# A change to a kernel

A Trainium2 kernel in Tile. Each change is traced through the code before it is run; then its result is given, and at the end why.

## The inputs

From the reference program:

~~~python
D_MODEL = 1024
BATCH = 1
SEQ = 2048
DEPTH = 1
D_MIX = D_MODEL
DN_WIDTH = D_MIX // 2
DN_HEADS = 4
DN_HEAD_DIM = DN_WIDTH // DN_HEADS
CONV_K = 4
DN_CHUNK = 64
SGU_WIDTH = D_MIX - DN_WIDTH
SGU_GROUPS = 4
SGU_GROUP_DIM = SGU_WIDTH // SGU_GROUPS
SGU_CHUNK = 128
IN_COLS = 4 * DN_WIDTH + 2 * DN_HEADS + 2 * SGU_WIDTH
MOE_GROUPS = 8
EXPERTS_PER_GROUP = 8
N_EXPERTS = MOE_GROUPS * EXPERTS_PER_GROUP
TOP_K = 2
D_EXPERT = D_MODEL // 2
MOE_BLOCK = 128
DEEPNORM_ALPHA = (2.0 * DEPTH) ** 0.25
DEEPNORM_BETA = (8.0 * DEPTH) ** -0.25
LN_EPS = 1e-5
RMS_EPS = 1e-6
kernel_name = "hybrid_deltanet_sgu_hmoe_deepnorm"
_first_inputs = setup_inputs
_narrow_inputs = setup_inputs
~~~

The reference program's inputs, by name, type and shape:

~~~text
x: float32 [1, 2048, 1024]
w_in: float32 [1, 1024, 3080]
conv_w: float32 [1, 4, 1536]
a_log: float32 [1, 4]
dt_bias: float32 [1, 4]
dn_norm_w: float32 [1, 128]
sgu_ln_g: float32 [1, 512]
sgu_ln_b: float32 [1, 512]
w_spatial: float32 [1, 4, 128, 128]
b_spatial: float32 [1, 4, 128]
w_out: float32 [1, 1024, 1024]
ln1_g: float32 [1, 1024]
ln1_b: float32 [1, 1024]
w_router_group: float32 [1, 1024, 8]
b_router_group: float32 [1, 8]
w_router_expert: float32 [1, 1024, 64]
b_router_expert: float32 [1, 64]
w_gate: float32 [1, 64, 1024, 512]
w_up: float32 [1, 64, 1024, 512]
w_down: float32 [1, 64, 512, 1024]
ln2_g: float32 [1, 1024]
ln2_b: float32 [1, 1024]
~~~

## The kernel

This version passes the check below. Parts that the changes do not touch are left out, as marked.

~~~python
import math
from contextlib import ExitStack
import numpy as np
import concourse.bass as bass
import concourse.tile as tile
from concourse import mybir
from concourse.masks import make_identity
F32 = mybir.dt.float32
FR = mybir.dt.float32r
BF = mybir.dt.bfloat16
I32 = mybir.dt.int32
U32 = mybir.dt.uint32
AF = mybir.ActivationFunctionType
OP = mybir.AluOpType
AX = mybir.AxisListType
PSUM = bass.MemoryType.PSUM
P = 128
D = 1024
S = 2048
NT = S // P
CH = 512
NCH = S // CH
TPC = CH // P
H = 4
KD = D // P
NE = 64
DE = 512
ALPHA = 2.0 ** 0.25
LN_EPS = 1e-5
RMS_EPS = 1e-6
ORDER = [g * 8 + j for j in range(8) for g in range(8)]
SENT = 4096
def bc(ap, shape):
    return ap.to_broadcast(shape)
def chain(*gens):
    for g in gens:
        yield from g
class Threads:
    def __init__(self):
        self.t = 0.0
        self.side = []
    def add(self, gen, prio, delay=0):
        s = [prio, self.t + delay, gen, True]
        self.side.append(s)
        self.side.sort(key=lambda x: x[0])
        return s
    def step(self, s):
        r = next(s[2], None)
        if r is None:
            s[3] = False
            self.side.remove(s)
            return
        pe, lat = r
        self.t = max(self.t, s[1]) + pe
        s[1] = self.t + lat
    def ready(self):
        for s in self.side:
            if s[1] <= self.t:
                return s
        return None
    def main(self, gen):
        for pe in gen:
            self.t += pe
            s = self.ready()
            n = 0
            while s is not None and n < 2:
                self.step(s)
                n += 1
                s = self.ready()
    def finish(self, *streams):
        self.until(lambda: not any(s[3] for s in (streams or self.side)))
    def until(self, cond):
        while not cond():
            s = self.ready()
            if s is None:
                s = min(self.side, key=lambda x: x[1])
            self.step(s)
class K:
    def __init__(self, tc, ins, out, scr):
        self.tc, self.nc, self.i, self.out, self.scr = tc, tc.nc, ins, out, scr
    def split(self, hi, lo, src):
        nc = self.nc
        nc.scalar.activation(hi, src, AF.Copy)
        nc.vector.tensor_tensor(lo, src, hi.bitcast(F32), OP.subtract)
    def mm3(self, out, xh, xl, wh, wl, start, stop):
        nc = self.nc
        nc.tensor.matmul(out, xh, wh, start=start, stop=False)
        nc.tensor.matmul(out, xh, wl, start=False, stop=False)
        nc.tensor.matmul(out, xl, wh, start=False, stop=stop)
    def consts(self, pool):
        nc = self.nc
        self.ident = pool.tile([P, P], F32, name="ident")
        make_identity(nc, self.ident)
        self.half = pool.tile([P, 16], F32, name="half")
        nc.vector.memset(self.half, -0.5)
    def rpow(self, out, in_, w):
        self.nc.gpsimd.tensor_tensor(out, in_, self.half[:, :w], OP.pow)
    def mixer(self, base, keep, moe_load):
        tc, nc, I = self.tc, self.nc, self.i
        ident = self.ident
        hb = [P, H, P]
        CB = 16
        NB = P // CB
        W = TPC * H
        sh = [P, TPC, H]
        WP = 1040
        right = ExitStack()
        left = ExitStack()
        def pool(ctx, name, bufs, side, space=None):
            kw = {"space": space} if space is not None else {}
            return ctx.enter_context(tc.tile_pool(name=name, bufs=bufs, side=side, reuse_waits="tile", **kw))
# ... lines 112 to 121 left out
        def prefill():
            if prefills:
                dst, src = prefills.pop()
                nc.sync.dma_start(dst.rearrange("p (a b) -> p a b", b=512), src)
        def mask(m):
            return bc(m.unsqueeze(1), hb)
        def rows(v):
            return bc(v.unsqueeze(2), hb)
        class Feed:
            def __init__(f, wp, pieces, parts, depth=2, ahead=2, width=WP):
                f.parts, f.width = parts, width
                f.wp, f.src, f.raw, f.out, f.depth, f.ahead = wp, list(pieces), [], [], depth, ahead
                f.next_load = f.next_split = f.next_get = 0
                f.limit = len(f.src)
            def load(f):
                while f.next_load < len(f.src) and f.next_load < f.next_split + f.depth:
                    ap, n, width, dst = f.src[f.next_load]
                    r = f.wp.tile([P, f.width], F32, tag="raw", bufs=f.depth, name="wr")
                    rv = r[:, :n * width].rearrange("p (k n) -> p k n", k=n)
                    nc.sync.dma_start(rv, ap)
                    f.raw.append(rv)
                    f.next_load += 1
            def split(f):
                ap, n, width, dst = f.src[f.next_split]
                if dst is None:
                    hi = f.wp.tile([P, f.width], FR, tag="hi", bufs=f.parts, name="whi")[:, :n * width].rearrange("p (k n) -> p k n", k=n)
                    lo = f.wp.tile([P, f.width], FR, tag="lo", bufs=f.parts, name="wlo")[:, :n * width].rearrange("p (k n) -> p k n", k=n)
                else:
                    hi, lo = dst()
                f.load()
                self.split(hi, lo, f.raw.pop(0))
                f.out.append((hi, lo))
                f.next_split += 1
                f.load()
            def get(f):
                f.next_get += 1
                while f.next_split < min(f.limit, f.next_get + f.ahead):
                    f.split()
                return f.out.pop(0)
        GV = [(0, 4), (4, 4)]
        def xtile():
            return (xp.tile([P, 2, CH], FR, tag="xh", name="xh"), xp.tile([P, 2, CH], FR, tag="xl", name="xl"))
        def pieces(c):
            xq = [(I["xT"][c, :, 2 * q:2 * q + 2, :], 2, CH, xtile) for q in range(4)]
            wv = [(I["w_v"][0, :, k:k + n, :], n, 260, None) for k, n in GV]
            pcs = [xq[0], wv[0], xq[1], xq[2], wv[1], xq[3]]
            pcs += [(I["w_v"][1, :, k:k + n, :], n, 260, None) for k, n in GV]
            pcs += [(I["w_q"][16 + h], KD, P, None) for h in range(H)]
            pcs += [(I["w_q"][m], KD, P, None) for m in range(16)]
            return pcs
        feed = Feed(wp, [p for c in range(NCH) for p in pieces(c)], 3)
# ... lines 173 to 175 left out
        ones = cp.tile([P, P], F32, name="ones")
        nc.vector.memset(ones, 1.0)
        tri = cp.tile([P, P], F32, name="tri")
        nc.gpsimd.affine_select(tri, ones, pattern=[[1, P]], compare_op=OP.is_ge, fill=0.0,
                                base=0, channel_multiplier=-1)
        gts = cp.tile([P, P], F32, name="gts")
        nc.gpsimd.affine_select(gts, ones, pattern=[[-1, P]], compare_op=OP.is_gt, fill=0.0,
                                base=0, channel_multiplier=1)
        convw = cp.tile([P, 12, 4], F32, name="convw")
        nc.sync.dma_start(convw, I["conv_w"])
        alog = cp.tile([P, H], F32, name="alog")
        nc.sync.dma_start(alog, I["a_log"].partition_broadcast(P))
        dtb = cp.tile([P, H], F32, name="dtb")
        nc.sync.dma_start(dtb, I["dt_b"].partition_broadcast(P))
        sgg = cp.tile([P, H], F32, name="sgg")
        nc.sync.dma_start(sgg, I["sgu_g"])
        sgb = cp.tile([P, H], F32, name="sgb")
        nc.sync.dma_start(sgb, I["sgu_b"])
        dnw = cp.tile([P, 1], F32, name="dnw")
        nc.sync.dma_start(dnw, I["dn_w"])
        wsT = cp.tile(hb, F32, name="wsT")
        nc.sync.dma_start(wsT, I["w_sp"])
        cst = cp.tile(hb, F32, name="cst")
        nc.sync.dma_start(cst.rearrange("p g t -> p (g t)"), I["b_sp"].partition_broadcast(P))
        zero = cp.tile([P, 512], F32, name="zero")
        fill = cp.tile([P, 512], I32, name="fill")
        blk = {P: ones}
        bm = {}
        id16 = cp.tile([P, CB, CB], F32, name="id16")
        hpos = cp.tile([P, 16], F32, name="hpos")
        carry = cp.tile([P, 12, 3], F32, name="carry")
        St = [sp.tile(hb, F32, name=f"S{z}", bufs=1) for z in range(2)]
        def setup():
# ... lines 209 to 215 left out
            for b in (16, 32, 64):
                t = cp.tile([P, P], F32, name=f"blk{b}")
# ... lines 218 to 224 left out
            for b in (16, 32, 64):
                t = cp.tile([P, P], F32, name=f"bm{b}")
# ... lines 227 to 232 left out
        def setup_cst():
            pr = psd.tile([P, 512], F32, tag="dn", name="prs")
            nc.tensor.matmul(pr, ones, wsT.rearrange("p g t -> p (g t)"), start=True, stop=True)
            for g in range(H):
                nc.vector.scalar_tensor_tensor(cst[:, g, :], pr[:, g * P:(g + 1) * P], sgb[:, g:g + 1], cst[:, g, :],
                                               OP.mult, OP.add)
# ... lines 239 to 246 left out
        def four(lhsT, rhs, name):
            p = psd.tile(hb, F32, tag="dn", name=name)
            for h in range(H):
                nc.tensor.matmul(p[:, h, :], lhsT(h), rhs(h), start=True, stop=True)
            return p
        def tfour(src, name):
            p = psd.tile(hb, F32, tag="dn", name=name)
            for h in range(H):
                nc.tensor.transpose(p[:, h, :], src(h), ident)
            return p
        def sumsq(pt, out4):
            sq = tp.tile(hb, F32, tag="ta", bufs=5, name="sq")
            nc.scalar.activation(sq, pt, AF.Square)
            nc.vector.tensor_reduce(out4, sq, AX.X, OP.add)
        class O:
            pass
        def xsl(t, k, s):
            return t[k // 2][:, k % 2, s]
        def xpiece(o, q):
            while len(o.xh) <= q:
                h, l = o.feed.get()
                o.xh.append(h), o.xl.append(l)
        def tokmajor(o, width, fin):
            ps = [psb.tile([P, 512], F32, tag="big", name="pz") for _ in range(TPC)]
# ... lines 271 to 281 left out
        def chmajor(o, fin, last=False):
# ... lines 283 to 286 left out
            ps = psb.tile([P, 512], F32, tag="big", name="pm")
# ... lines 288 to 294 left out
        def conv(o, m, out):
            def fin(ps):
                pj = bp.tile([P, CH + 3], F32, tag="pj", name="pj")
                nc.gpsimd.tensor_copy(pj[:, :3], carry[:, m, :])
                nc.scalar.activation(pj[:, 3:], ps, AF.Copy)
                nc.scalar.activation(out, ps, AF.Copy, scale=convw[:, m, 3:4])
                nc.gpsimd.tensor_copy(carry[:, m, :], pj[:, CH:])
                for j in range(3):
                    nc.vector.scalar_tensor_tensor(out, pj[:, j:j + CH], convw[:, m, j:j + 1], out, OP.mult, OP.add)
                o.late = lambda: nc.scalar.activation(out, out, AF.Silu)
            return chmajor(o, fin)
        def start(c):
            o = O()
            o.c = c
            o.xh, o.xl, o.late, o.feed = [], [], None, feed
            feed.limit = (c + 1) * 28
            return o
        def main_a(o, prev, side, done):
            if prev is not None:
                done(prev.vp)
            o.ba = sp.tile([P, TPC, 8], F32, tag="ba", name="ba", bufs=1)
            o.vg = [bp.tile([P, 512], F32, tag="kv", name="vg", bufs=5) for _ in range(TPC)]
            def fin0(t, ps):
                nc.vector.tensor_copy(o.ba[:, t, :], ps[:, :8])
                nc.scalar.activation(o.vg[t][:, :252], ps[:, 8:260], AF.Gelu_apprx_tanh)
            def fin1(t, ps):
                nc.scalar.activation(o.vg[t][:, 252:], ps[:, :260], AF.Gelu_apprx_tanh)
            def finu(h):
                return lambda ps: nc.scalar.activation(o.uT[:, h, :], ps, AF.Gelu_apprx_tanh)
# ... lines 324 to 330 left out
            o.uT = bp.tile([P, H, CH], F32, tag="G", name="uT", bufs=1)
# ... lines 332 to 336 left out
        def main_b(o, prev, side, done):
# ... lines 338 to 340 left out
            for h in range(H):
# ... lines 342 to 344 left out
                ks.append(bp.tile([P, CH], F32, tag="kv", name="kT", bufs=5))
# ... lines 346 to 350 left out
            for h in range(H):
# ... lines 352 to 354 left out
                v = bp.tile([P, CH], F32, tag="kv", name="vT", bufs=5)
# ... lines 356 to 359 left out
            o.qT = [fp.tile([P, CH], F32, tag="qT", name="qT") for _ in range(H)]
# ... lines 361 to 366 left out
            o.zT = fp.tile([P, H, CH], F32, tag="zT", name="zT", bufs=1)
            def finz(h):
                def f(ps):
                    nc.scalar.activation(o.zT[:, h, :], ps, AF.Silu)
                    nc.vector.tensor_scalar(o.zT[:, h, :], o.zT[:, h, :], dnw, None, op0=OP.mult)
                return f
# ... lines 373 to 375 left out
        def gate_norm(o):
            o.mv, o.rs = [], []
            for t in range(TPC):
                mv = sp.tile([P, H, 2], F32, tag="mv", bufs=4, name="mv")
                for g in range(H):
                    st = sp.tile([P, 6], F32, tag="st", name="st")
                    nc.vector.bn_stats(st, o.vg[t][:, g * P:(g + 1) * P])
                    nc.vector.bn_aggr(mv[:, g, :], st)
                rs = sp.tile([P, H], F32, tag="rs", bufs=4, name="rs")
# ... lines 385 to 394 left out
        def gating(o):
            for t in range(TPC):
                pm = four(lambda g: o.vg[t][:, g * P:(g + 1) * P], lambda g: wsT[:, g, :], "pmx")
                yt = tp.tile(hb, F32, tag="ta", bufs=5, name="yts")
                for g in range(H):
                    nc.vector.scalar_tensor_tensor(yt[:, g, :], pm[:, g, :], sgg[:, g:g + 1], cst[:, g, :], OP.mult, OP.add)
                nc.vector.tensor_tensor(yt, yt, o.uT[:, :, t * P:(t + 1) * P], OP.mult)
                yield 870, 3000
                nc.sync.dma_start(self.scr["yT"][o.c, :, 4:8, t * P:(t + 1) * P], yt)
        def gates(o):
            ba = o.ba
            g3 = sp.tile(sh, F32, tag="g3", name="g3", bufs=1)
            ab = sp.tile(sh, F32, tag="gab", name="gab", bufs=1)
            mx = sp.tile(sh, F32, tag="gmx", name="gmx", bufs=1)
            be = sp.tile(sh, F32, tag="be", name="be", bufs=1)
            bsq = o.bsq = sp.tile(sh, F32, tag="bsq", name="bsq", bufs=1)
# ... lines 411 to 423 left out
            pg = psd.tile([P, 512], F32, tag="dn", name="pg")
# ... lines 425 to 427 left out
            o.eg = sp.tile([P, 3, TPC, H], F32, tag="eg", name="eg")
# ... lines 429 to 431 left out
            for t in range(TPC):
                gm = tp.tile(hb, F32, tag="ta", bufs=5, name="gm")
# ... lines 434 to 436 left out
            for t in range(TPC):
                pd = psd.tile([P, 512], F32, tag="dn", name="pd")
                nc.tensor.matmul(pd, gts, gms[t].rearrange("p h i -> p (h i)"), start=True, stop=True)
                d = fp.tile(hb, F32, tag="dec", name="dec")
# ... lines 441 to 445 left out
        def blocks(d):
            return d.rearrange("w b r s -> (b r) w s")
        def after(s):
            while s[3]:
                yield 0, 500
        def ktrans(o, ks):
            o.kt = [fp.tile(hb, F32, tag="kt", name="kt") for _ in range(TPC)]
            rk = o.rk = sp.tile(sh, F32, tag="rk", name="rk", bufs=1)
            for t in range(TPC):
                pt = tfour(lambda h: ks[h][:, t * P:(t + 1) * P], "ptk")
                nc.scalar.activation(o.kt[t], pt, AF.Copy)
                sumsq(pt, rk[:, t, :])
                yield 440, 500
        def kprep(o):
            o.ktT = []
            G = o.G = bp.tile([P, TPC, H, P], F32, tag="G", name="G", bufs=1)
            Gc = sp.tile([P, W, CB], F32, tag="Gc", name="Gc", bufs=1)
# ... lines 463 to 472 left out
            for t in range(TPC):
                p2 = tfour(lambda h: o.kt[t][:, h, :], "p2")
                kT = fp.tile(hb, F32, tag="ktT", name="ktT")
# ... lines 476 to 478 left out
            for t in range(TPC):
# ... lines 480 to 482 left out
                gd = tp.tile(hb, F32, tag="ta", bufs=5, name="gd")
# ... lines 484 to 488 left out
            L = sp.tile([P, CB, CB], F32, tag="L", name="L", bufs=1)
            nc.sync.dma_start(L, self.scr["blk"][0].rearrange("w b r s -> (w b) r s"))
            o.L = L
        def merge(o):
            yield 0, 5000
            Tt = sp.tile([P, CB, CB], F32, tag="Tt", name="Tt", bufs=1)
            nc.vector.tensor_copy(Tt, id16)
            pr = sp.tile([P, CB, CB], F32, tag="pr", name="pr", bufs=1)
# ... lines 497 to 500 left out
            Ti = sp.tile([P, CB, CB], F32, tag="Ti", name="Ti", bufs=1)
# ... lines 502 to 507 left out
            for z in range(2):
                d = sp.tile([P, W, CB], F32, tag=f"xy{z}", name=f"xy{z}", bufs=1)
# ... lines 510 to 513 left out
            def expand(t):
                XY = []
                for z in range(2):
                    m = bp.tile(hb, F32, tag="XY"[z], name="XY"[z])
                    for h in range(H):
                        nc.vector.tensor_tensor(m[:, h, :].rearrange("p (b s) -> p b s", s=CB),
                                                bc(XYc[z][:, t * H + h, :].unsqueeze(1), [P, NB, CB]),
                                                blk[CB].rearrange("p (b s) -> p b s", s=CB), OP.mult)
                    XY.append(m)
                return XY
            def bmask(t, b):
                B = bp.tile(hb, F32, tag="B", name="B")
                nc.gpsimd.tensor_tensor(B, o.G[:, t], mask(bm[b]), OP.mult)
                return B
            def q(B, X):
                p1 = four(lambda h: B[:, h, :], lambda h: X[:, h, :], "pq")
                Q = bp.tile(hb, F32, tag="Q", name="Q")
                nc.scalar.activation(Q, p1, AF.Copy)
                return Q
            def xq(X, Y, Q):
                p2 = four(lambda h: Y[:, h, :], lambda h: Q[:, h, :], "pxq")
                nc.vector.tensor_tensor(X, X, p2, OP.subtract)
            def tr(X, Y):
                p3 = tfour(lambda h: X[:, h, :], "py")
                nc.scalar.activation(Y, p3, AF.Copy)
            for t in range(0, TPC, 2):
                u = (t, t + 1)
                XY = [expand(v) for v in u]
                B = [bmask(v, 16) for v in u]
                yield 0, 3000
                for b in (16, 32, 64):
                    Q = []
# ... lines 546 to 548 left out
                    if b < 64:
                        B = [bmask(v, 2 * b) for v in u]
# ... lines 551 to 557 left out
                for z in range(2):
                    T = fp.tile(hb, F32, tag="T", name="T")
                    nc.gpsimd.tensor_tensor(T, XY[z][0], o.dec[t + z], OP.mult)
                    o.T[t + z] = T
        def vprep(o, vs):
            o.vb = []
            for t in range(TPC):
                pt = tfour(lambda h: vs[h][:, t * P:(t + 1) * P], "ptv")
                v = fp.tile(hb, F32, tag="vb", name="vb")
                nc.vector.tensor_tensor(v, pt, rows(o.bsq[:, t, :]), OP.mult)
                o.vb.append(v)
                yield 440, 0
        def qprep(o):
            o.rq = rq = sp.tile([P, TPC, H], F32, tag="rq", name="rq")
            for t in range(TPC):
                pt = tfour(lambda h: o.qT[h][:, t * P:(t + 1) * P], "ptq")
                sumsq(pt, rq[:, t, :])
                yield 440, 0
            rqf = rq.rearrange("p t h -> p (t h)")
            nc.vector.tensor_scalar(rqf, rqf, RMS_EPS, float(P), op0=OP.add, op1=OP.mult)
            self.rpow(rqf, rqf, W)
            o.rq2 = sp.tile([P, TPC, H], F32, tag="rq2", name="rq2")
            nc.vector.tensor_tensor(o.rq2, rq, rq, OP.mult)
        def attn(o):
            o.at = []
            for t in range(TPC):
                tsl = slice(t * P, (t + 1) * P)
                pa = four(lambda h: o.ktT[t][:, h, :], lambda h: o.qT[h][:, tsl], "pa")
                nc.vector.tensor_tensor(o.dec[t], pa, o.dec[t], OP.mult)
                o.at.append(o.dec[t])
                yield 870, 0
        def scan(o):
            o.outs = []
            SL = 3500
            def out(t, y, ro):
                nc.vector.tensor_tensor(ro, ro, o.rq[:, t, :], OP.mult)
                nc.vector.tensor_tensor(y, y, rows(ro), OP.mult)
                yield 0, 6000
                py = tfour(lambda h: y[:, h, :], "pyt")
                yt = tp.tile(hb, F32, tag="ta", bufs=5, name="ytd")
                nc.vector.tensor_tensor(yt, py, o.zT[:, :, t * P:(t + 1) * P], OP.mult)
                yield 440, 3000
                nc.sync.dma_start(self.scr["yT"][o.c, :, 0:4, t * P:(t + 1) * P], yt)
            for t in range(TPC):
                tsl = slice(t * P, (t + 1) * P)
                S0, S1 = St[t % 2], St[(t + 1) % 2]
                pp = four(lambda h: o.ktT[t][:, h, :], lambda h: S0[:, h, :], "pp")
                R = tp.tile(hb, F32, tag="R", bufs=1, name="R")
                nc.vector.tensor_tensor(R, pp, rows(o.eg[:, 0, t, :]), OP.mult)
                nc.vector.tensor_tensor(R, o.vb[t], R, OP.subtract)
                po = four(lambda h: o.qT[h][:, tsl], lambda h: S0[:, h, :], "po")
                nc.gpsimd.tensor_tensor(o.kt[t], o.kt[t], rows(o.eg[:, 1, t, :]), OP.mult)
                yield 1740, SL
                y = tp.tile(hb, F32, tag="o", name="o")
                nc.vector.tensor_tensor(y, po, rows(o.eg[:, 0, t, :]), OP.mult)
                pv = four(lambda h: o.T[t][:, h, :], lambda h: R[:, h, :], "pv")
                V = tp.tile(hb, F32, tag="V", bufs=1, name="V")
                nc.scalar.activation(V, pv, AF.Copy)
                yield 870, SL
                pS = four(lambda h: o.kt[t][:, h, :], lambda h: V[:, h, :], "pS")
                for h in range(H):
                    nc.vector.scalar_tensor_tensor(S1[:, h, :], S0[:, h, :], o.eg[:, 2, t, h:h + 1], pS[:, h, :],
                                                   OP.mult, OP.add)
                p4 = four(lambda h: o.at[t][:, h, :], lambda h: V[:, h, :], "p4")
                nc.vector.tensor_tensor(y, y, p4, OP.add)
                ro = sp.tile([P, H], F32, tag="ro", name="ro")
# ... lines 624 to 626 left out
                self.rpow(ro, ro, H)
                o.outs.append(run.add(out(t, y, ro), 1, 5000))
                yield 1740, SL
        run = Threads()
        o = start(0)
        setup()
        prev = None
        for c in range(NCH):
            if prev is not None:
                prev.sc = run.add(chain(after(prev.mrg), after(prev.qp), attn(prev), scan(prev)), 0)
            run.main(main_a(o, prev, run.add, run.finish))
            run.main(main_b(o, prev, run.add, run.finish))
            prev, o = o, (start(c + 1) if c + 1 < NCH else None)
        run.finish(prev.mrg, prev.qp)
        run.finish()
        while prefills:
            prefill()
        left.close()
        cp2 = pool(base, "o_c", 1, "left")
        yp = pool(base, "o_y", 4, "left")
        wp2 = pool(base, "o_w", 2, "left")
        bp2 = pool(base, "o_b", 2, "left")
        sp2 = pool(base, "o_s", 1, "left")
        g1 = cp2.tile([P, D], F32, name="g1")
        nc.sync.dma_start(g1, I["ln1_g"].partition_broadcast(P))
        b1 = cp2.tile([P, D], F32, name="b1")
        nc.sync.dma_start(b1, I["ln1_b"].partition_broadcast(P))
        wr = cp2.tile([P, KD, 72], F32, name="wr")
        nc.sync.dma_start(wr, I["w_r"])
        br = cp2.tile([P, 72], F32, name="br")
        nc.sync.dma_start(br, I["b_r"].partition_broadcast(P))
        io64 = cp2.tile([P, NE], F32, name="io64")
        nc.gpsimd.iota(io64, pattern=[[1, NE]], base=0, channel_multiplier=0, allow_small_or_imprecise_dtypes=True)
        tok = cp2.tile([P, NT], I32, name="tok")
        nc.gpsimd.iota(tok, pattern=[[P, NT]], base=0, channel_multiplier=1)
        tokm = cp2.tile([P, NT], F32, name="tokm")
        nc.gpsimd.iota(tokm, pattern=[[P, NT]], base=-SENT, channel_multiplier=1, allow_small_or_imprecise_dtypes=True)
        onesb = cp2.tile([P, P], BF, name="onesb")
        nc.vector.memset(onesb, 1.0)
        lts = cp2.tile([P, P], BF, name="lts")
        nc.gpsimd.affine_select(lts, onesb, pattern=[[1, P]], compare_op=OP.is_gt, fill=0.0,
                                base=0, channel_multiplier=-1)
        eacc = cp2.tile([P, NE], BF, name="eacc")
        nc.vector.memset(eacc, 0.0)
        scat = []
        def ytile(kp, n):
            return lambda: (yp.tile([P, 2, CH], FR, tag="yh", name="yh").rearrange("p a (b n) -> p (a b) n", n=n),
                            yp.tile([P, 2, CH], FR, tag="yl", name="yl").rearrange("p a (b n) -> p (a b) n", n=n))
        units = [(c, 0, TPC) for c in range(NCH - 1)] + [(NCH - 1, t, 2) for t in range(0, TPC, 2)]
        pcs = []
        for c, t0, nt in units:
            kp = 1024 // (nt * P)
            ysl = slice(t0 * P, (t0 + nt) * P)
            y = [(self.scr["yT"][c, :, k:k + kp, ysl], kp, nt * P, ytile(kp, nt * P)) for k in range(0, KD, kp)]
            if nt == TPC:
                w = [(I["w_out"][:, k:k + 2, z * 512:(z + 1) * 512], 2, 512, None) for z in range(2) for k in range(0, KD, 2)]
                pcs += [p for pr in zip(y, w) for p in pr] + w[4:]
            else:
                w = [(I["w_out"][:, k:k + 1, :], 1, D, None) for k in range(KD)]
                pcs += [y[0]] + w[:kp] + [y[1]] + w[kp:]
        feed = Feed(wp2, pcs, 3, width=1024)
        loads = []
        def main_c(o, side):
            c, t0, nt = o.unit
            kp, halves = 1024 // (nt * P), 1 if nt == TPC else 2
            o.xr, o.ln, o.done, yy = [], 0, 0, []
            o.st = sp2.tile([P, TPC, 2, 6], F32, tag="st", name="st2")
            def residual(t):
                if o.before is not None:
                    run.until(lambda: o.before.done > t or o.before.done == len(o.before.xr))
                tt = c * TPC + t0 + t
                o.xr.append(bp2.tile([P, D], F32, tag="xr", bufs=4, name="xr"))
                nc.sync.dma_start(o.xr[t], I["x"][tt * P:(tt + 1) * P, :])
            for z in range(0, 2, halves):
                ps = [[psb.tile([P, 512], F32, tag="big", name="po2") for _ in range(halves)] for _ in range(nt)]
                for k in range(KD):
                    if z == 0 and k % kp == 0:
                        yy.append(feed.get())
                    if halves == 2 or k % 2 == 0:
                        hi, lo = feed.get()
                    if z == 0 and 0 <= k - 4 < nt:
                        residual(k - 4)
                    for t in range(nt):
                        ts = slice(t * P, (t + 1) * P)
                        yh, yl = (v[:, k % kp, ts] for v in yy[k // kp])
                        for h in range(halves):
                            ws = (slice(None), 0, slice(h * 512, (h + 1) * 512)) if halves == 2 else (slice(None), k % 2)
                            self.mm3(ps[t][h], yh, yl, hi[ws], lo[ws], k == 0, k == KD - 1)
                        yield 650 * halves
                    if z == 1 and k < nt:
                        nc.vector.bn_stats(o.st[:, k, 0, :], o.xr[k][:, :512])
                    if loads:
                        loads.pop(0)()
                for t in range(nt):
                    for h in range(halves):
                        zz = slice((z + h) * 512, (z + h + 1) * 512)
                        nc.vector.scalar_tensor_tensor(o.xr[t][:, zz], o.xr[t][:, zz], ALPHA, ps[t][h], OP.mult, OP.add)
            side(norm(o), 1)
            bc = side(logits(o), 2, 14000)
            o.rt = side(chain(after(bc), *([after(o.before.rt)] if o.before is not None else []), route(o)), 3)
        def norm(o):
            c, t0, nt = o.unit
            mv = sp2.tile([P, TPC, 2], F32, tag="mv", name="mv2")
            rs = sp2.tile([P, 2, TPC], F32, tag="rs", name="rs2")
            for t in range(nt):
                for z in range(2):
                    if z == 1 or nt < TPC:
                        nc.vector.bn_stats(o.st[:, t, z, :], o.xr[t][:, z * 512:(z + 1) * 512])
                nc.vector.bn_aggr(mv[:, t, :], o.st[:, t])
            nc.vector.tensor_scalar(rs[:, 0, :nt], mv[:, :nt, 1], LN_EPS, None, op0=OP.add)
            self.rpow(rs[:, 0, :nt], rs[:, 0, :nt], nt)
            yield 0, 1000
            nc.vector.scalar_tensor_tensor(rs[:, 1, :nt], mv[:, :nt, 0], -1.0, rs[:, 0, :nt], OP.mult, OP.mult)
            for t in range(nt + 1):
                if t < nt:
                    nc.scalar.activation(o.xr[t], o.xr[t], AF.Identity, bias=rs[:, 1, t:t + 1], scale=rs[:, 0, t:t + 1])
                if t > 0:
                    xr = o.xr[t - 1]
                    nc.vector.tensor_tensor(xr, xr, g1, OP.mult)
                    (nc.gpsimd if t % 2 else nc.vector).tensor_tensor(xr, xr, b1, OP.add)
                    o.ln = t
                yield 0, 700
        def logits(o):
            c, t0, nt = o.unit
            t0 += c * TPC
            o.pl = psd.tile([P, TPC, 72], F32, tag="dn", name="pl")
            for t, xr in enumerate(o.xr):
                while o.ln <= t:
                    yield 0, 500
                hT = bp2.tile([P, KD, P], F32, tag="hT", name="hT")
                for z in range(2):
                    pt = tfour(lambda k: xr[:, (4 * z + k) * P:(4 * z + k + 1) * P], "pt")
                    nc.scalar.activation(hT[:, 4 * z:4 * z + 4, :], pt, AF.Copy)
                yield 880, 2500
                nc.sync.dma_start(self.scr["h"][(t0 + t) * P:(t0 + t + 1) * P, :], xr)
                o.done = t + 1
                for k in range(KD):
                    nc.tensor.matmul(o.pl[:, t, :], hT[:, k, :], wr[:, k, :], start=k == 0, stop=k == KD - 1)
                yield 1000, 0
        def route(o):
            c, t0, nt = o.unit
            lg = sp2.tile([P, TPC, 72], F32, tag="lg", name="lg")[:, :nt]
            nc.vector.tensor_tensor(lg, o.pl[:, :nt], bc(br.unsqueeze(1), [P, nt, 72]), OP.add)
            yield from self.route(c * TPC + t0, lg, sp2, psd, io64, tok, tokm, onesb, lts, eacc, scat)
        prev.sc = run.add(chain(attn(prev), scan(prev)), 0)
        before = None
        for u, unit in enumerate(units):
            o = O()
            o.unit, o.before = unit, before
            if u == 2:
                run.finish(prev.sc)
                run.finish(*prev.outs)
                right.close()
                moe_load()
                keep["ring"] = {i: [] for i in range(2)}
                loads = [lambda i=i, k=k: keep["ring"][i].append(self.load1(i, k)) for i in range(2) for k in range(12)]
            run.main(main_c(o, run.add))
            before = o
        while loads:
            loads.pop(0)()
        run.finish()
        pc = psd.tile([P, NE], F32, tag="dn", name="pc")
        nc.tensor.matmul(pc, onesb, eacc, start=True, stop=True)
# ... lines 790 to 792 left out
    def route(self, t0, lg, sp, psd, io64, tok, tokm, onesb, lts, eacc, scat):
        tc, nc = self.tc, self.nc
        T = lg.shape[1]
        def s3(n, tag, dt=F32):
            return sp.tile([P, TPC, n], dt, tag=tag, name=tag)[:, :T]
# ... lines 798 to 801 left out
        gf = s3(1, "gf")
        nc.vector.tensor_copy(gf, gi[:, :, 0:1])
        oh = s3(8, "oh")
        nc.vector.tensor_tensor(oh, bc(io64[:, 0:8].unsqueeze(1), [P, T, 8]), bc(gf, [P, T, 8]), OP.is_equal)
        ex = s3(8, "ex")
        nc.vector.tensor_tensor(ex, lg[:, :, 0:8], bc(gm[:, :, 0:1], [P, T, 8]), OP.subtract)
        nc.scalar.activation(ex, ex, AF.Exp)
        wm = s3(64, "wm")
        for t in range(T):
            nc.vector.tensor_tensor(wm[:, t, :].rearrange("p (g e) -> p g e", g=8),
                                    lg[:, t, 8:72].rearrange("p (g e) -> p g e", g=8),
                                    bc(oh[:, t, :].unsqueeze(2), [P, 8, 8]), OP.mult)
        yield 0, 1000
        wi = s3(8, "wi")
# ... lines 816 to 820 left out
        ee = s3(2, "ee")
        nc.vector.tensor_copy(ee, ei[:, :, 0:2])
        nc.vector.scalar_tensor_tensor(ee, bc(gf, [P, T, 2]), 8.0, ee, OP.mult, OP.add)
        d = s3(1, "d")
        nc.vector.tensor_tensor(d, em[:, :, 1:2], em[:, :, 0:1], OP.subtract)
        nc.scalar.activation(d, d, AF.Exp)
        E1, E2, EB = s3(64, "E1"), s3(64, "E2"), s3(64, "EB", BF)
        ib = bc(io64.unsqueeze(1), [P, T, NE])
        nc.vector.tensor_tensor(E1, ib, bc(ee[:, :, 0:1], [P, T, NE]), OP.is_equal)
        nc.vector.tensor_tensor(E2, ib, bc(ee[:, :, 1:2], [P, T, NE]), OP.is_equal)
        nc.vector.tensor_tensor(EB, E1, E2, OP.add)
        yield 0, 22000
        pp = psd.tile([P, T, NE], F32, tag="dn", name="pp2")
# ... lines 834 to 843 left out
        w2 = s3(2, "w2")
# ... lines 845 to 849 left out
        rec = sp.tile([P, TPC, 2, 4], I32, tag="rec", bufs=2, name="rec")[:, :T]
        nc.vector.tensor_copy(rec[:, :, :, 0], bc(tok[:, t0:t0 + T].unsqueeze(2), [P, T, 2]))
        nc.vector.tensor_copy(rec[:, :, :, 1].bitcast(F32), w2)
        yield 500, 0
# ... lines 854 to 858 left out
        row = sp.tile([P, TPC, 2], I32, tag="row", bufs=2, name="row")[:, :T]
# ... lines 860 to 862 left out
        nc.vector.tensor_scalar(key, po, float(P), float(NE), op0=OP.is_ge, op1=OP.mult)
# ... lines 864 to 866 left out
        tt = slice(t0, t0 + T)
        nc.vector.scalar_tensor_tensor(rec[:, :, :, 2], cf[:, :, ::-1], float(S), bc(tokm[:, tt].unsqueeze(2), [P, T, 2]), OP.mult, OP.add)
        nc.vector.tensor_scalar(rec[:, :, :, 2], rec[:, :, :, 2], SENT, None, op0=OP.add)
        nc.vector.tensor_tensor(key, cf[:, :, ::-1], bc(tokm[:, tt].unsqueeze(2), [P, T, 2]), OP.mult)
        nc.vector.tensor_scalar(rec[:, :, :, 3], key, float(SENT), None, op0=OP.add)
        for t in range(T):
            for j in range(2):
# ... lines 874 to 878 left out
                for other in scat:
                    tc.declare_no_dep(ins, other, reason="a row of the table belongs to one expert and one position")
                scat.append(ins)
    def phase3(self, ctx, keep):
        tc, nc, I = self.tc, self.nc, self.i
        cp = ctx.enter_context(tc.tile_pool(name="p3c", bufs=1))
        wp = ctx.enter_context(tc.tile_pool(name="p3w", bufs=3))
        tp = ctx.enter_context(tc.tile_pool(name="p3t", bufs=2))
        sp = ctx.enter_context(tc.tile_pool(name="p3s", bufs=4))
        ps_g = ctx.enter_context(tc.tile_pool(name="p3pg", bufs=4, space=PSUM))
        ps_d = ctx.enter_context(tc.tile_pool(name="p3pd", bufs=2, space=PSUM))
        ps_t = ctx.enter_context(tc.tile_pool(name="p3pt", bufs=2, space=PSUM))
        ident = self.ident
        slots, nb = keep["slots"], keep["nb"]
        NX = 3
        NL = 33
        NU = 6
        g2 = cp.tile([P, D], F32, name="g2")
        nc.sync.dma_start(g2, I["ln2_g"].partition_broadcast(P))
        b2 = cp.tile([P, D], F32, name="b2")
        nc.sync.dma_start(b2, I["ln2_b"].partition_broadcast(P))
        XG = [cp.tile([P, D], F32, name=f"XG{z}") for z in range(NX)]
# ... lines 901 to 904 left out
        def ioff(ap):
            return bass.IndirectOffsetOnAxis(ap=ap.bitcast(U32), axis=0)
        def gather(xg, idx):
            nc.gpsimd.indirect_dma_start(out=xg, out_offset=None, in_=self.scr["h"], in_offset=ioff(idx[:, 0:1]),
                                         bounds_check=S - 1, oob_is_err=False)
        scatters, gathers = [], []
        def order_free(ins, i, others, every):
            for j, other in others:
                if every or (i - j) % 8:
                    tc.declare_no_dep(ins, other, reason="other rows")
        def start_f(i, xg, idx):
            f = tp.tile([P, D], F32, tag="f", name="f", bufs=3)
            nc.scalar.activation(f, xg, AF.Copy, scale=ALPHA)
            if i is None or i >= 8:
                ins = nc.gpsimd.indirect_dma_start(out=f, out_offset=None, in_=sums, in_offset=ioff(idx[:, 3:4]),
                                                   bounds_check=S - 1, oob_is_err=False)
                if i is not None:
                    ins = getattr(ins, "ins", ins)
                    order_free(ins, i, scatters, False)
                    gathers.append((i, ins))
            return f
        def transp(xg):
            a = tp.tile([P, KD, P], FR, tag="xh", name="exh")
            b = tp.tile([P, KD, P], FR, tag="xl", name="exl")
            for z in range(2):
                pt = ps_t.tile([P, 4, P], F32, tag="tr", name="ept")
                for k in range(4):
                    nc.tensor.transpose(pt[:, k, :], xg[:, (4 * z + k) * P:(4 * z + k + 1) * P], ident)
                zs = slice(4 * z, 4 * z + 4)
                self.split(a[:, zs, :], b[:, zs, :], pt)
            return a, b
        def gate_up(x, ws, mid=None):
            xh, xl = x
            pg = ps_g.tile([P, DE], F32, tag="gu", name="pg3")
            pu = ps_g.tile([P, DE], F32, tag="gu", name="pu3")
            for k in range(KD):
                hi = wp.tile([P, D], FR, tag="hi", name="ehi")
                lo = wp.tile([P, D], FR, tag="lo", name="elo")
                self.split(hi, lo, ws[k])
                self.mm3(pg, xh[:, k, :], xl[:, k, :], hi[:, :DE], lo[:, :DE], k == 0, k == KD - 1)
                self.mm3(pu, xh[:, k, :], xl[:, k, :], hi[:, DE:], lo[:, DE:], k == 0, k == KD - 1)
                if k == 2 and mid is not None:
                    mid()
            sg = tp.tile([P, DE], F32, tag="sg", name="sg")
# ... lines 949 to 951 left out
        def down(sg, ws):
            pt = ps_t.tile([P, 4, P], F32, tag="tr", name="hpt")
            for k in range(4):
                nc.tensor.transpose(pt[:, k, :], sg[:, k * P:(k + 1) * P], ident)
            hT = tp.tile([P, 4, P], F32, tag="hT", name="hT3")
            nc.scalar.activation(hT, pt, AF.Copy)
            pd = [ps_d.tile([P, 512], F32, tag="dn", name="epd") for _ in range(2)]
            for k in range(4):
                for z in range(2):
                    nc.tensor.matmul(pd[z], hT[:, k, :], ws[8 + k][:, z * 512:(z + 1) * 512], start=k == 0, stop=k == 3)
            return pd
        def finish(i, pd, f, idx):
            w = idx[:, 1:2].bitcast(F32)
            st = sp.tile([P, 2, 6], F32, tag="st", name="st3")
# ... lines 966 to 969 left out
            mv = sp.tile([P, 2], F32, tag="mv", name="mv3")
            nc.vector.bn_aggr(mv, st)
            rs = sp.tile([P, 2], F32, tag="rs", name="rs3")
# ... lines 973 to 975 left out
            o = tp.tile([P, D], F32, tag="o", name="o3")
# ... lines 977 to 979 left out
            last = sp.tile([P, 1], I32, tag="last", name="last")
# ... lines 981 to 989 left out
        FI = AF.Copy
        ov = cp.tile([P, NE], F32, name="ov")
        cum = [cp.tile([P, NE], F32, name=f"cum{z}") for z in range(2)]
# ... lines 993 to 1001 left out
        nov = cp.tile([P, 1], I32, name="nov")
        nc.vector.tensor_copy(nov, src[:, NE - 1:NE])
        el = cp.tile([P, NL + 1], F32, name="el")
        bl = cp.tile([P, NL + 1], F32, name="bl")
        li = cp.tile([P, NL + 1], F32, name="li")
        nc.gpsimd.iota(li, pattern=[[1, NL + 1]], base=0, channel_multiplier=0, allow_small_or_imprecise_dtypes=True)
        for z in range(0, NL + 1, 16):
            n = min(16, NL + 1 - z)
            t = tp.tile([P, D], F32, tag="o", name="o3").rearrange("p (l e) -> p l e", e=NE)[:, :n]
# ... lines 1011 to 1016 left out
        pt64 = cp.tile([P, 1], F32, name="pt64")
        nc.gpsimd.iota(pt64, pattern=[[0, 1]], base=P * NE, channel_multiplier=NE, allow_small_or_imprecise_dtypes=True)
        nc.vector.scalar_tensor_tensor(bl, bl, float(P * NE), bc(pt64, [P, NL + 1]), OP.mult, OP.add)
        lists = [cp.tile([P, NL + 1, 13], I32, name=f"lists{z}") for z in range(2)]
        wrow = cp.tile([P, 12], F32, name="wrow")
# ... lines 1022 to 1027 left out
        tix = cp.tile([P, 2 * NU + 1, 4], I32, name="tix")
        nc.vector.memset(tix, SENT)
        def table(ix, ls):
            nc.gpsimd.indirect_dma_start(out=ix, out_offset=None, in_=self.scr["tab"], in_offset=ioff(ls[:, 12:13]),
                                         bounds_check=S * NE - 1, oob_is_err=False)
        we = I["w_e"].rearrange("e p k n -> (e p k) n")
        def load(i):
            if i < NE:
                return self.load(i)
            ws = []
            for k in range(12):
                r = self.rp.tile([P, D], F32, tag="raw", name="er")
                nc.gpsimd.indirect_dma_start(out=r, out_offset=None, in_=we, in_offset=ioff(lists[0][:, i - NE, k:k + 1]),
                                             bounds_check=NE * P * 12 - 1, oob_is_err=False)
                ws.append(r)
            return ws
        def sl(i):
            return slots[:, order[i], :] if i < NE else tix[:, i - NE, :]
        def run(lo, hi, wss):
            fs, ws = {}, dict(wss)
            def start(i):
                fs[i] = start_f(i if i < NE else None, XG[i % NX], sl(i))
# ... lines 1050 to 1056 left out
            def mid(i):
                if pend is not None:
                    finish(*pend)
                if i not in fs:
                    start(i)
# ... lines 1062 to 1090 left out
    def run(self):
        tc = self.tc
        with ExitStack() as ctx:
            cp = ctx.enter_context(tc.tile_pool(name="base", bufs=1, side="left"))
            self.consts(cp)
            keep = {"nb": cp.tile([P, NE], I32, name="nb"), "slots": cp.tile([P, NE, 4], I32, name="slots")}
# ... lines 1097 to 1103 left out
    def ring(self, ctx):
        self.rp = ctx.enter_context(self.tc.tile_pool(name="p3r", bufs=25, side="right", reuse_waits="tile"))
    def load1(self, i, k):
        r = self.rp.tile([P, D], F32, tag="raw", name="er")
        self.nc.sync.dma_start(r, self.i["w_e"][ORDER[i], :, k, :])
        return r
    def load(self, i):
        return [self.load1(i, k) for k in range(12)]
# ... lines 1112 to 1137 left out
_IN_ORDER = ["x", "xT", "w_q", "w_v", "conv_w", "w_sp", "b_sp", "sgu_g", "sgu_b", "dn_w", "a_log", "dt_b", "w_out",
             "ln1_g", "ln1_b", "ln2_g", "ln2_b", "w_r", "b_r", "w_e"]
def kernel(**inputs):
# ... lines 1141 to 1144 left out
    ins = {k: nc.dram_tensor("in_" + k, v.shape, F32, kind="ExternalInput").ap() for k, v in arrays.items()}
    out = nc.dram_tensor("out_0", (2 * S, D), F32, kind="ExternalOutput").ap()
# ... lines 1147 to 1155 left out
~~~

## The check

Each version is built for the chip and then run in the instruction-level simulator with its race detector on. The run must end, and the outputs must be finite and agree with the reference within bounds. A version can fail by a data race, a semaphore race, a deadlock, NaN or inf, wrong values, a read of memory that it has not written, or a refusal by the build. The simulator fills memory that was never written with NaN and refuses most reads of bytes that still belong to an earlier tile. Tile gives a tile its slot at its first write; tiles of one tag take their slots in the order in which the code first writes them, while other ready work may be reordered; a deadlock over slots is found when the kernel is built. The race detector takes semaphore waits and drains, with what follows from them, as order. Queue order serves between TensorE's matmuls and transposes, except in the row-tile case below; on another engine it does not order a compute instruction's write after an earlier compute instruction's read, whatever the distance. It also counts as data races, when nothing orders them, two engines on one PSUM bank and 32-partition quadrant, reads included; two matmuls from different row tiles of one tiling mode into one bank and quadrant; and two Pool instructions in which different Q7 cores both read or both write the same 16 partitions, the cores being counted from each operand's start partition. A wait on an engine's compute instruction covers its earlier compute instructions. Most reads of SBUF or PSUM bytes last written under another tensor's name are refused, padding included.

## Change 1, to the kernel above

~~~diff
--- before.py
+++ after.py
@@ -684,7 +684,8 @@
             else:
                 w = [(I["w_out"][:, k:k + 1, :], 1, D, None) for k in range(KD)]
                 pcs += [y[0]] + w[:kp] + [y[1]] + w[kp:]
-        feed = Feed(wp2, pcs, 3, width=1024)
+        feed = Feed(wp2, pcs, 2, ahead=1, width=1024)
+        NXR, rows_of = 6, []
         loads = []
         def main_c(o, side):
             c, t0, nt = o.unit
@@ -692,10 +693,12 @@
             o.xr, o.ln, o.done, yy = [], 0, 0, []
             o.st = sp2.tile([P, TPC, 2, 6], F32, tag="st", name="st2")
             def residual(t):
-                if o.before is not None:
-                    run.until(lambda: o.before.done > t or o.before.done == len(o.before.xr))
+                rows_of.append((o, t))
+                if len(rows_of) > NXR:
+                    v, z = rows_of[-1 - NXR]
+                    run.until(lambda: v.done > z)
                 tt = c * TPC + t0 + t
-                o.xr.append(bp2.tile([P, D], F32, tag="xr", bufs=4, name="xr"))
+                o.xr.append(bp2.tile([P, D], F32, tag="xr", bufs=NXR, name="xr"))
                 nc.sync.dma_start(o.xr[t], I["x"][tt * P:(tt + 1) * P, :])
             for z in range(0, 2, halves):
                 ps = [[psb.tile([P, 512], F32, tag="big", name="po2") for _ in range(halves)] for _ in range(nt)]
@@ -704,8 +707,12 @@
                         yy.append(feed.get())
                     if halves == 2 or k % 2 == 0:
                         hi, lo = feed.get()
-                    if z == 0 and 0 <= k - 4 < nt:
-                        residual(k - 4)
+                    if z == 0 and k < nt:
+                        if k < 2:
+                            residual(k)
+                    if z == 0 and k >= KD - 2:
+                        for t in range(k - KD + 4, nt, 2):
+                            residual(t)
                     for t in range(nt):
                         ts = slice(t * P, (t + 1) * P)
                         yh, yl = (v[:, k % kp, ts] for v in yy[k // kp])
@@ -722,7 +729,7 @@
                         zz = slice((z + h) * 512, (z + h + 1) * 512)
                         nc.vector.scalar_tensor_tensor(o.xr[t][:, zz], o.xr[t][:, zz], ALPHA, ps[t][h], OP.mult, OP.add)
             side(norm(o), 1)
-            bc = side(logits(o), 2, 14000)
+            bc = side(logits(o), 2, 19000)
             o.rt = side(chain(after(bc), *([after(o.before.rt)] if o.before is not None else []), route(o)), 3)
         def norm(o):
             c, t0, nt = o.unit
@@ -799,12 +806,14 @@
         for t in range(T):
             nc.vector.max(gm[:, t, :], lg[:, t, 0:8])
             nc.vector.max_index(gi[:, t, :], gm[:, t, :], lg[:, t, 0:8])
+        yield 0, 500
         gf = s3(1, "gf")
         nc.vector.tensor_copy(gf, gi[:, :, 0:1])
         oh = s3(8, "oh")
         nc.vector.tensor_tensor(oh, bc(io64[:, 0:8].unsqueeze(1), [P, T, 8]), bc(gf, [P, T, 8]), OP.is_equal)
         ex = s3(8, "ex")
         nc.vector.tensor_tensor(ex, lg[:, :, 0:8], bc(gm[:, :, 0:1], [P, T, 8]), OP.subtract)
+        yield 0, 500
         nc.scalar.activation(ex, ex, AF.Exp)
         wm = s3(64, "wm")
         for t in range(T):
@@ -818,12 +827,14 @@
         for t in range(T):
             nc.vector.max(em[:, t, :], wi[:, t, :])
             nc.vector.max_index(ei[:, t, :], em[:, t, :], wi[:, t, :])
+        yield 0, 500
         ee = s3(2, "ee")
         nc.vector.tensor_copy(ee, ei[:, :, 0:2])
         nc.vector.scalar_tensor_tensor(ee, bc(gf, [P, T, 2]), 8.0, ee, OP.mult, OP.add)
         d = s3(1, "d")
         nc.vector.tensor_tensor(d, em[:, :, 1:2], em[:, :, 0:1], OP.subtract)
         nc.scalar.activation(d, d, AF.Exp)
+        yield 0, 500
         E1, E2, EB = s3(64, "E1"), s3(64, "E2"), s3(64, "EB", BF)
         ib = bc(io64.unsqueeze(1), [P, T, NE])
         nc.vector.tensor_tensor(E1, ib, bc(ee[:, :, 0:1], [P, T, NE]), OP.is_equal)
@@ -841,6 +852,7 @@
         pg = s3(1, "pg")
         nc.vector.tensor_reduce(pg, ex, AX.X, OP.add)
         nc.vector.reciprocal(pg, pg)
+        yield 500, 500
         w2 = s3(2, "w2")
         r = s3(1, "r")
         nc.vector.tensor_scalar(r, d, 1.0, None, op0=OP.add)
@@ -850,12 +862,13 @@
         rec = sp.tile([P, TPC, 2, 4], I32, tag="rec", bufs=2, name="rec")[:, :T]
         nc.vector.tensor_copy(rec[:, :, :, 0], bc(tok[:, t0:t0 + T].unsqueeze(2), [P, T, 2]))
         nc.vector.tensor_copy(rec[:, :, :, 1].bitcast(F32), w2)
-        yield 500, 0
+        yield 0, 500
         po = s3(2, "po")
         nc.vector.tensor_tensor(E1, E1, pp, OP.mult)
         nc.vector.tensor_reduce(po[:, :, 0:1], E1, AX.X, OP.add)
         nc.vector.tensor_tensor(E2, E2, pp, OP.mult)
         nc.vector.tensor_reduce(po[:, :, 1:2], E2, AX.X, OP.add)
+        yield 0, 500
         row = sp.tile([P, TPC, 2], I32, tag="row", bufs=2, name="row")[:, :T]
         rowv = s3(2, "rowv", I32)
         nc.vector.scalar_tensor_tensor(rowv, po, float(NE), ee, OP.mult, OP.add)
@@ -864,6 +877,7 @@
         nc.vector.tensor_tensor(key, key, ee, OP.add)
         nc.vector.tensor_tensor(cf[:, :, 0:1], key[:, :, 0:1], key[:, :, 1:2], OP.is_lt)
         nc.vector.tensor_scalar(cf[:, :, 1:2], cf[:, :, 0:1], -1.0, 1.0, op0=OP.mult, op1=OP.add)
+        yield 0, 500
         tt = slice(t0, t0 + T)
         nc.vector.scalar_tensor_tensor(rec[:, :, :, 2], cf[:, :, ::-1], float(S), bc(tokm[:, tt].unsqueeze(2), [P, T, 2]), OP.mult, OP.add)
         nc.vector.tensor_scalar(rec[:, :, :, 2], rec[:, :, :, 2], SENT, None, op0=OP.add)
~~~

### Trace

1. The hunks, in diff order.
   - `Feed(wp2, pcs, 2, ahead=1, width=1024)`: tags "hi" and "lo" of `wp2` go from 3 to 2 slots, and lookahead goes from 2 to 1. `NXR, rows_of = 6, []` is new.
   - `residual`: a new wait condition. Tag "xr" of `bp2` goes from 4 to 6 slots.
   - `main_c` loop: residual rows are loaded at k=0, 1 and k=6, 7 instead of k=4..7.
   - `logits` start delay goes from 14000 to 19000.
   - `route`: seven added yields, and `yield 500, 0` becomes `yield 0, 500`. They touch tags gm, gi, gf, ex, ei, d, pg, po, cf in `sp2` and the "dn" PSUM tile `pp`.

2. Feed arguments and space. The signature is `(wp, pieces, parts, depth=2, ahead=2, width)`, so parts=2, ahead=1 and depth stays 2. Each slot is 1024*4 = 4096 bytes. Removed: one "hi" and one "lo", 8192 bytes. Added: two "xr" of `[P, D]` F32, 8192 bytes. Both pools are on the left side and open together, so the net change is exactly 0.

3. Feed with two parts, full unit (nt=4, kp=2). The pieces are y0 w0 y1 w1 y2 w2 y3 w3 w4..w7. `while f.next_split < min(f.limit, f.next_get + f.ahead)`: get 1 (y0) splits y0 and w0; get 2 (w0) splits y1; get 3 (y1) splits w1; get 4 (w1) splits y2; get 5 (y2) splits w2. Does w2 take a slot still to be read? It takes w0's, whose matmuls were at k=0 and 1, while get 5 is at k=4. In the z=1 pass, get 9 (w4, k=0) splits w5 into w3's slot, and w3 was last used at z=0, k=7. Both are already read in code order.

4. Half unit (nt=2, kp=4): y0 w0 w1 w2 w3 y1 w4..w7. Get w1 at k=1 splits w2 into w0's slot; w0's matmuls were at k=0. Get w3 at k=3 splits y1, and get y1 at k=4 splits w4 into w2's slot, read at k=2. At the last unit `f.limit` stops the lookahead. No tile needs a third slot.

5. The y tiles have 4 slots in `yp`. All four of a full unit live through z=1. The next unit's y0 is split at get 12 (z=1, k=6) and takes the old y0, last read at z=1, k=1. The next y1 is split in the next unit. The raw ring: `f.load()` before the split tops it up to two, `f.raw.pop(0)` is read by `split`, and only then is another loaded. Unchanged.

6. Can the feed read `scr["yT"][3]` before it is written? Chunk 3 is written by `scan(prev)` and by gating. Its pieces are loaded at most two beyond the split, so near the end of u=2, and `run.finish(prev.sc)` with `run.finish(*prev.outs)` stands before u=2. The shorter lookahead only makes these loads later.

7. Residual rows. nt=4: k=0 gives row 0, k=1 row 1; k=6 gives `range(2, 4, 2)` = row 2; k=7 gives `range(3, 4, 2)` = row 3. nt=2: rows 0 and 1 at k=0 and 1, while `range(2, 2, 2)` and `range(3, 2, 2)` are empty. `o.xr.append` therefore meets indices 0, 1, 2, 3 in order, and `o.xr[t]` is valid. The inner `for t` is overwritten by the following `for t in range(nt)`. The `v, z` assigned in `residual` are local, so the loop's `z` survives.

8. Are all rows written before their first read? The first readers are the `scalar_tensor_tensor` after z=0, k=7, and `bn_stats` at z=1. Row 3's DMA is issued in the k=7 trip. Yes.

9. Slot wait for "xr". The n-th row with n>6 waits on row n-6, the previous holder if slots rotate. Unit 0 uses rows 1-4 and unit 1 rows 5 and 6 at k=0, 1, free. Row 7 (unit 1, row 2) waits `unit0.done > 0`; row 8 waits unit 0 row 1. Unit 2: rows 9, 10 wait unit 0 rows 2, 3; rows 11, 12 wait unit 1 rows 0, 1. Unit 3: rows 13, 14 wait unit 1 rows 2, 3. Unit 4: rows 15, 16 wait unit 2 rows 0, 1. Every waited row belongs to an earlier unit, whose `norm` and `logits` were added to the side list, so `min(self.side, ...)` never meets an empty list with the condition false.

10. Does `done > z` mean all readers are issued? In `logits` the transposes and then `nc.sync.dma_start(self.scr["h"]..., xr)` precede `o.done = t + 1`, and `norm` has passed the row because of `while o.ln <= t`. No later code reads `xr`. The new DMA's wait thus points only at earlier instructions, so no cycle forms. The overwrite against the h DMA is ordered by the generated semaphore; the Trainium skill (DMA page) says queue placement alone would not do this.

11. `run.until` inside `main_c` steps side generators only, so the running main generator is not re-entered. It can draw `scan` forward, which is harmless: finishing an already ended stream gives `s[3]` False.

12. "st" of `sp2` has one slot. Unit u+1 writes it at z=1; `norm(u)` reads all of `st(u)` in its first step, with priority 1 and no delay, thus near the start of unit u+1. The moved residuals do not change that.

13. Yields in `route`. Which shared tiles could another thread reuse meanwhile? The single-slot tags gm, gi, gf, ex, wm, d, E1, E2 appear in the printed code only in `route`. Routes are serial by `after(o.before.rt)`. `norm` uses "mv", "rs", "st", which are separate tags. `eacc` is likewise touched by one route at a time. Names keep their order: `gf` follows `gi`, `Exp` follows the subtraction, and `w2` follows the reciprocal. Some route lines are left out.

14. PSUM "dn" held longer: `pp` now lives over `yield 500, 500`, `yield 0, 500` and is read by the two products with `pp`, before the next new yield. Could held tiles exhaust the tag? A full unit is 16*2600 = 41600 of main time. Route 0 starts within unit 1, giving `pl` or `pp`, plus one transient: two. Unit 1's logits starts 19000 after unit 1 ends, by when scan has been finished at u=2. At the tail, with unit 1's end as 0: logits 2 starts near 69000, route 2 runs roughly 85000 to 113000, logits 3 starts near 94000 and logits 4 near 117000. A cautious upper bound is `pl(3)`, `pl(4)`, `pp(2)` plus one transpose: four. The pool's depth is in left-out lines; eight banks with four "big" tiles open at once in `main_c` leave room for four. The estimate sits at or below that.

15. Tag "hT" has 2 slots, and one is held per running `logits`. A full unit's logits takes about 17000 and starts lie over 20000 apart, so at most two overlap. No third holder.

16. Accumulation in `pl`: each t's group of 8 matmuls runs without a yield inside, in its own columns. By the Trainium skill (PSUM page), a later `first_mm` clears bits, not data, so finished columns stay. The new delays do not open a group.

17. `right.close()` at u=2: surviving threads are `norm`, `logits` and `route`, which use `bp2`, `sp2` and psd; `psd` is used long after the close by unchanged code. Nothing new reaches a closed pool.

18. Weighing. No fault is found. The riskiest new access is the DMA for row 7 into a recycled "xr" slot, closed by `run.until(lambda: v.done > z)` with `v` always an earlier unit. The residual risk is a slot deadlock on "dn" from shifted timing. The forecast is a pass.

Verdict before the run: it passes the check (chance of passing: 87 in 100).

### Result

The version passed the check.

## Why change 1 passed

A near version deadlocked:

~~~text
DeadlockException: Deadlock detected!
Tile xr_9628 (needed by I-9629, InstDMACopy from kernel.py::699) is waiting for a slot of tag 'xr' (without tag= or offset=, a tile's tag is its name) of pool 'o_b' (bufs=6); all of that tag's slots are held by xr_8755, xr_8785, xr_9008, xr_9046, xr_9323, xr_9359.
Tile er_10527 (needed by I-10528, InstDMACopy from kernel.py::1119) is waiting for a slot of tag 'raw' of pool 'p3r' (bufs=25); all of that tag's slots are held by er_10525, er_8783, er_8805, er_8836, er_8886, er_8957, er_8971, er_9035, er_9073, er_9124, er_9172, er_9217, er_9232, er_9252, er_9266, er_9286, er_9300, er_9351, er_9379, er_9404, er_9455, er_9495, er_9551, er_9571, er_9605.
[cut]
~~~

From that version to this one:

~~~diff
--- before.py
+++ after.py
@@ -686,4 +686,5 @@
                 pcs += [y[0]] + w[:kp] + [y[1]] + w[kp:]
         feed = Feed(wp2, pcs, 2, ahead=1, width=1024)
+        NXR, rows_of = 6, []
         loads = []
         def main_c(o, side):
@@ -693,8 +694,10 @@
             o.st = sp2.tile([P, TPC, 2, 6], F32, tag="st", name="st2")
             def residual(t):
-                if o.before is not None:
-                    run.until(lambda: o.before.done > t - 2 or o.before.done == len(o.before.xr))
+                rows_of.append((o, t))
+                if len(rows_of) > NXR:
+                    v, z = rows_of[-1 - NXR]
+                    run.until(lambda: v.done > z)
                 tt = c * TPC + t0 + t
-                o.xr.append(bp2.tile([P, D], F32, tag="xr", bufs=6, name="xr"))
+                o.xr.append(bp2.tile([P, D], F32, tag="xr", bufs=NXR, name="xr"))
                 nc.sync.dma_start(o.xr[t], I["x"][tt * P:(tt + 1) * P, :])
             for z in range(0, 2, halves):
~~~

The weak point is reuse of the six "xr" slots across units of unequal length. The units have 4, 4, 4, 2 and 2 rows, so row 15, the first of the last unit, needs the slot of row 9, the first row of unit 2, two units back. `v, z = rows_of[-1 - NXR]` picks exactly that row, and `run.until(lambda: v.done > z)` first issues its transposes and its store to `self.scr["h"]`.

The near version looked only at `o.before`. At t=0 its condition `o.before.done > t - 2` is `done > -2`, always true.

Its message lists six holders and asks for xr_9628. Ring loads start at unit 2, and er_8783 lies between xr_8755 and xr_8785. The holders are therefore likely unit 2's rows 0 to 3 and unit 3's two rows, and xr_9628 is likely unit 4's row 0.

The timing fits: unit 2's `logits` is delayed 19000, and unit 3's main stream lasts about 8*2*1300 = 20800, so little of `logits` had been issued. The new row was then written in the code ahead of the readers that would free its slot. The rule that a tag's slots are taken in code order comes from the stated check, and the full tag from the message.

On a chip. No chip run of this version is shown, and a pass in the simulator leaves that open.

The trace in hindsight. The forecast was right. Step 9 decided it: its pairing "rows 15, 16 wait unit 2 rows 0, 1" recounts correctly, and step 10 rightly ties `o.done = t + 1` to the last reader.

Step 12 is false for units 3 and 4: "Unit u+1 writes it at z=1". There `range(0, 2, halves)` is `range(0, 2, 2)`, so z is only 0 and `norm` itself writes "st".

Step 14 rests on left-out pool depths and on guessed times such as "near 69000". The pass settles that no slot deadlock arises on "dn", "hT" or the two-part feed, not how many "dn" tiles overlap.

To carry over. When a tag's slot count grows beyond one unit's rows, the units differ in length and the slots rotate, pair each allocation with the one exactly that many earlier, and check that the wait covers that row, even when it lies two units back.
